# A change to a kernel

A Trainium2 kernel in Tile. Each change is traced through the code before it is run; then its result is given, and at the end why.

## The inputs

From the reference program:

~~~python
D_MODEL = 1024
BATCH = 1
SEQ = 4096
DEPTH = 2
DEC_BATCH = 8
DEC_SEQ = 16
PAST_LEN = 2048
CHUNK = 64
N_A_LAYERS = DEPTH // 2
N_B_LAYERS = DEPTH - N_A_LAYERS
D_RNN = D_MODEL
N_RG_BLOCKS = 4
RG_BLOCK = D_RNN // N_RG_BLOCKS
CONV_WIDTH = 4
RG_C = 8.0
N_HEADS = 16
HEAD_DIM = 64
N_KV_HEADS = 2
GROUP = N_HEADS // N_KV_HEADS
WINDOW = 128
WIN_CHUNKS = WINDOW // CHUNK
EPS = 1e-6
kernel_name = "yoco_rglru_swa_sink_stream_step"
_drawn_inputs = setup_inputs
def setup_inputs(seed: int = 0) -> dict:
    key = jax.random.key(seed)
    ks = iter(jax.random.split(key, 32))
    nrm = lambda shape, scale: jax.random.normal(next(ks), shape, jnp.float32) * scale
    f32 = jnp.float32
    kv_len = min(WINDOW, PAST_LEN)
    u = jax.random.uniform(next(ks), (N_A_LAYERS, D_RNN), f32, 0.9, 0.999)
    a_base = u ** (1.0 / RG_C)
    a_lambda = jnp.log(a_base) - jnp.log1p(-a_base)
    return {
        "x_prompt": nrm((BATCH, SEQ, D_MODEL), 1.0),
        "x_sample": nrm((DEC_BATCH, DEC_SEQ, D_MODEL), 1.0),
        "cache_k": nrm((DEC_BATCH, kv_len, N_KV_HEADS, HEAD_DIM), 1.0),
        "cache_v": nrm((DEC_BATCH, kv_len, N_KV_HEADS, HEAD_DIM), 1.0),
        "state_conv": nrm((N_A_LAYERS, DEC_BATCH, CONV_WIDTH - 1, D_RNN), 1.0),
        "state_rglru": nrm((N_A_LAYERS, DEC_BATCH, D_RNN), 0.5),
        "a_norm": 1.0 + nrm((N_A_LAYERS, D_MODEL), 0.02),
        "a_w_in": nrm((N_A_LAYERS, D_MODEL, 2 * D_RNN), D_MODEL ** -0.5),
        "a_conv_w": nrm((N_A_LAYERS, CONV_WIDTH, D_RNN), CONV_WIDTH ** -0.5),
        "a_conv_b": nrm((N_A_LAYERS, D_RNN), 0.02),
        "a_gate_a_w": nrm((N_A_LAYERS, N_RG_BLOCKS, RG_BLOCK, RG_BLOCK), RG_BLOCK ** -0.5),
        "a_gate_a_b": nrm((N_A_LAYERS, D_RNN), 0.02),
        "a_gate_x_w": nrm((N_A_LAYERS, N_RG_BLOCKS, RG_BLOCK, RG_BLOCK), RG_BLOCK ** -0.5),
        "a_gate_x_b": nrm((N_A_LAYERS, D_RNN), 0.02),
        "a_lambda": a_lambda,
        "a_w_out": nrm((N_A_LAYERS, D_RNN, D_MODEL), D_RNN ** -0.5),
        "kv_norm": 1.0 + nrm((D_MODEL,), 0.02),
        "w_kv": nrm((D_MODEL, 2 * N_KV_HEADS * HEAD_DIM), D_MODEL ** -0.5),
        "k_norm": 1.0 + nrm((HEAD_DIM,), 0.02),
        "b_norm": 1.0 + nrm((N_B_LAYERS, D_MODEL), 0.02),
        "b_w_in": nrm((N_B_LAYERS, D_MODEL, 2 * N_HEADS * HEAD_DIM), D_MODEL ** -0.5),
        "q_norm": 1.0 + nrm((N_B_LAYERS, HEAD_DIM), 0.02),
        "sinks": nrm((N_B_LAYERS, N_HEADS), 0.5),
        "b_w_out": nrm((N_B_LAYERS, N_HEADS * HEAD_DIM, D_MODEL), (N_HEADS * HEAD_DIM) ** -0.5),
    }
def setup_inputs(seed=0):
    import zlib
    import numpy as np
    out = dict(_drawn_inputs(seed))
    spreads = {}
    factors = {'a_norm': 2.806,
     'a_gate_a_b': 8.0,
     'a_gate_x_b': 7.769,
     'kv_norm': 2.813,
     'k_norm': 2.894,
     'b_norm': 8.0,
     'q_norm': 8.0,
     'sinks': 34.256}
    for name, (base, spread) in spreads.items():
        noise = np.random.default_rng([zlib.crc32(name.encode()), seed]).standard_normal(out[name].shape)
        drawn = base * np.exp(spread * noise) if base else spread * noise
        out[name] = __import__('jax').numpy.asarray(drawn.astype(out[name].dtype))
    for name, factor in factors.items():
        out[name] = (out[name] * factor).astype(out[name].dtype)
    return out
~~~

## The kernel

This version passes the check below. Parts that the changes do not touch are left out, as marked.

~~~python
from contextlib import ExitStack
import concourse.bass as bass
import concourse.tile as tile
from concourse import mybir
from concourse.masks import make_identity
from concourse._compat import with_exitstack
F16 = mybir.dt.float16
BF16 = mybir.dt.bfloat16
F32 = mybir.dt.float32
U32 = mybir.dt.uint32
I32 = mybir.dt.int32
AF = mybir.ActivationFunctionType
OP = mybir.AluOpType
AX = mybir.AxisListType.X
PSUM = bass.MemoryType.PSUM
DRAM = bass.MemoryType.DRAM
P = 128
KT = 8
NB = 256
NS = 128
EPS = 1e-6
# ... lines 22 to 26 left out
    def col(self):
        self.ncol = getattr(self, "ncol", 0) + 1
        return self.cols[:, self.ncol - 1:self.ncol]
# ... lines 30 to 37 left out
    nc.vector.tensor_scalar(p.bitcast(U32), p.bitcast(U32), 0x7F800000, None, op0=OP.bitwise_and)
    return p
def rsqrt(e, v, scale, eps, tag):
    nc = e.nc
    w = list(v.shape)
    x = e.sm.tile(w, F32, name="rx" + tag)
    y = e.sm.tile(w, F32, name="ry" + tag)
    t = e.sm.tile(w, F32, name="rt" + tag)
    if isinstance(eps, float):
        nc.vector.tensor_scalar(x, v, scale, eps, op0=OP.mult, op1=OP.add)
    else:
        nc.vector.scalar_tensor_tensor(x, v, scale, eps, op0=OP.mult, op1=OP.add)
    nc.vector.tensor_scalar(t.bitcast(U32), x.bitcast(U32), 1, None, op0=OP.logical_shift_right)
    nc.vector.tensor_scalar(y.bitcast(I32), t.bitcast(I32), -1.0, float(0x5F3759DF), op0=OP.mult, op1=OP.add)
    nc.vector.tensor_scalar(x, x, -0.5, None, op0=OP.mult)
    for _ in range(3):
        nc.vector.tensor_tensor(t, y, y, op=OP.mult)
        nc.vector.tensor_tensor(t, t, x, op=OP.mult)
        nc.vector.scalar_tensor_tensor(y, t, 1.5, y, op0=OP.add, op1=OP.mult)
    return y
def absmax_rows(e, mx, fac, tag):
    m1 = e.sm.tile([P, 1], F32, name="m1" + tag)
    e.nc.vector.tensor_tensor_reduce(mx, mx, fac, scale=1.0, scalar=2.0 ** -100, op0=OP.mult, op1=OP.max, accum_out=m1)
    return m1
def absmax_all(e, m1, tag):
    nc = e.nc
    ps = e.ps_s.tile([P, 512], F32, name="pss")[:, :P]
    nc.tensor.matmul(ps, m1.to_broadcast([P, P]), e.ident, start=True, stop=True)
    m2 = e.sm.tile([P, 1], F32, name="m2" + tag)
    nc.vector.tensor_reduce(m2, ps, axis=AX, op=OP.max)
# ... lines 68 to 71 left out
    nc.vector.tensor_scalar(m.bitcast(U32), m.bitcast(U32), 0x7F800000, None, op0=OP.bitwise_and)
    s = e.sm.tile([P, 1], F32, name="is" + tag)
    nc.vector.tensor_scalar(s.bitcast(I32), m.bitcast(I32), -1.0, float((2 * 127 + 6 + up) << 23), op0=OP.mult, op1=OP.add)
    return s, m
class Prep:
    def __init__(self, e, w, src, ranges, ends, pool, act=()):
# ... lines 78 to 82 left out
        self.raw = [w[:, k + 2] for k in range(n_in)]
# ... lines 84 to 86 left out
        self.src = src[:, n_in:]
        self.mx = e.sm.tile([P, len(ranges)], F32, name=f"mx{len(ranges)}", bufs=2 if len(ranges) < 8 else 3)
# ... lines 89 to 93 left out
        for i, (k, c0, c1) in enumerate(self.ranges):
            if k in pieces and k in self.act:
                junk = e.tmp.tile([P, 512], BF16, name="junk", bufs=1)[:, :c1 - c0]
# ... lines 97 to 115 left out
    def finish(self):
        e, nc, w = self.e, self.e.nc, self.w
        wid = w.shape[2]
        s_, si = e.col(), e.col()
# ... lines 120 to 125 left out
        for i, (k, c0, c1) in enumerate(self.ranges[self.pool:], self.pool):
            r = self.raw[k][:, c0:c1]
            nc.gpsimd.tensor_tensor(r, r, gs[:, i:i + 1].to_broadcast([P, c1 - c0]), op=OP.mult)
        for i, (k, c0, c1) in enumerate(self.ranges):
            f, r = w[:, k].bitcast(F16), self.raw[k][:, c0:c1]
            hi, lo = f[:, c0:c1], f[:, wid + c0:wid + c1]
# ... lines 132 to 138 left out
def part(w, k, a, c0, c1):
    n = w.shape[-1]
    return w[:, k].bitcast(F16)[:, a * n + c0:a * n + c1]
def prep_slot(e, slot, src, fac, facabs, ends, wid=512, pool=6, act=()):
# ... lines 143 to 201 stand in the diff
        pass
def weave(gens, sides):
    i = 0
    for f in sides.get(0, ()):
        f()
    for g in gens:
        for _ in g:
            i += 1
            for f in sides.get(i, ()):
                f()
    return i
def dyn_scale(e, mx, tag):
    nc = e.nc
    with e.tc.high_priority():
        s, p = inv_scale(e, absmax_rows(e, mx, e.one8[:, 0:mx.shape[1]], tag), 13, tag)
    si = e.sm.tile([P, 1], F32, name="di" + tag)
    nc.vector.tensor_scalar(si, p, 2.0 ** -13 / XS, None, op0=OP.mult)
    return s, si
# ... lines 220 to 226 stand in the diff
    nc.scalar.activation(t, t, AF.Exp, scale=-1.0)
    nc.vector.tensor_scalar(z, t, 2.0, None, op0=OP.add)
# ... lines 229 to 233 left out
        nc.vector.tensor_tensor(acc, acc, z2, op=OP.mult)
        nc.vector.tensor_scalar(acc, acc, 1.0 / d, None, op0=OP.add)
    nc.vector.tensor_tensor(acc, acc, z, op=OP.mult)
# ... lines 237 to 250 left out
    e.sstate = e.keep.tile([P, NB], F32, name="sstate")
# ... lines 252 to 265 left out
        setattr(e, nm, e.keep.tile([P, w, KT], F32, name=nm))
# ... lines 267 to 292 left out
    work = e.sm.tile([P, 20], F32, name="pairw")
# ... lines 294 to 317 left out
def a_pair_gates(e, p):
    nc = e.nc
    _, gi = e.prep[p][1].finish()
# ... lines 321 to 325 left out
    e.wO = [prep_slot(e, 5 + o, e.ins["a_w_out"][o], e.one8, e.one8, ends[:, 2 * o:2 * o + 2], act=(0,)[o:]) for o in range(2)]
def a_out_finish(e):
    e.soi = [w.finish()[1] for w in e.wO]
    e.wO = [w.w for w in e.wO]
class BlockA:
    def __init__(self, e, bi):
        self.e, self.bi = e, bi
# ... lines 333 to 381 stand in the diff
        W = e.wA[p]
        ps = e.ps_m.tile([P, 2, NB], F32, name="pm")[:, :, :n]
        for t in range(2):
# ... lines 385 to 397 stand in the diff
            self.hg = [hg[:, 2 * q:2 * q + 2] for q in range(4)]
        js = slice(2 * p, 2 * p + 2)
        px = self.proj(p, 0, mid)
        if self.sample:
# ... lines 402 to 427 left out
        self.st[p] = [xc, xhl]
    def silu(self, p):
        e, n, nc = self.e, self.n, self.e.nc
        pg = self.proj(p, 1)
# ... lines 432 to 435 left out
    def gates(self, p):
# ... lines 437 to 439 left out
        pr = e.ps_g.tile([P, 2, NB], F32, name="pg")[:, :, :n]
        pi = e.ps_g.tile([P, 2, NB], F32, name="pg")[:, :, :n]
        for w_, ps in enumerate((pr, pi)):
            for t in range(2):
                run(mm3(e, ps[:, t], lambda k, a: part(e.gW[p // 2][:, p % 2], w_, a, 256 * k + t * P, 256 * k + t * P + P), lambda k, b: xhl[:, b, k], range(2)))
        tr = e.tmp.tile([P, 2, NB], F32, name="tr", bufs=1)[:, :, :n]
# ... lines 446 to 455 left out
        nc.vector.scalar_tensor_tensor(th, tr, 1.0, th, op0=OP.add, op1=OP.mult)
# ... lines 457 to 478 left out
        hg = self.hg[p]
        for t in range(2):
            j = 2 * p + t
            nc.vector.scalar_tensor_tensor(hg[:, t], h[:, t], e.chg[:, 0, j:j + 1], v[:, t], op0=OP.mult, op1=OP.mult)
        e.anchor = nc.vector.tensor_reduce(self.mx[:, p:p + 1], hg, axis=mybir.AxisListType.XY, op=OP.max,
                                           apply_absolute_value=True), act
    def split(self):
# ... lines 486 to 499 stand in the diff
            nc.scalar.activation(hi, src, AF.Copy, scale=s)
            nc.vector.scalar_tensor_tensor(lo, src, s, hi, op0=OP.mult, op1=OP.subtract)
# ... lines 502 to 543 stand in the diff
        a_pair_gload(e, 1)
    a_pair_gin(e, 0)
    for p in range(4):
        bs.conv(p)
# ... lines 548 to 577 left out
    prev = b0
    wb = b_weights(e)
    for i in range(1, e.nblk):
        b = blocks[i]
        nxt = blocks[i + 1] if i + 1 < e.nblk else None
        first, last = i == 1, nxt is None
# ... lines 584 to 593 left out
        b.silu(0)
        if last:
# ... lines 596 to 603 stand in the diff
        b.silu(1)
        step()
# ... lines 606 to 617 stand in the diff
        if first:
            a_out_finish(e)
        if last:
            e.wG.append(b_fetch(e, "g0", 2))
        b.gates(1)
        step()
        if last:
            e.wKV = b_fetch(e, "kv", "4a")
# ... lines 626 to 652 stand in the diff
                e.store(e.outs["p_conv"], e.hist)
            b.silu(3)
            step()
# ... lines 656 to 688 stand in the diff
def b_eps(e, s, cols):
    nc = e.nc
    t = e.sm.tile([P, 1], F32, name="epst")
    nc.vector.tensor_scalar(t, s, XS, None, op0=OP.mult)
    nc.vector.tensor_tensor(t, t, t, op=OP.mult)
    nc.vector.tensor_scalar(t, t, EPS, None, op0=OP.mult)
    nc.vector.tensor_copy(cols, t.to_broadcast(list(cols.shape)))
def b_group(e, name, src, fac, facabs):
    nc = e.nc
    wid = src.shape[2]
    dst = e.dram.tile([P, KT, wid], F32, name=name)
    def piece(k):
        t = e.tmp.tile([P, 512], F32, name="bw")[:, :wid]
        e.load(t, src[:, k])
        return t
    mx = e.sm.tile([P, KT], F32, name="mx8", bufs=3)
# ... lines 705 to 711 left out
    for _ in range(3):
# ... lines 713 to 716 left out
    s_, si = e.col(), e.col()
# ... lines 718 to 722 left out
        hi, lo = (w.bitcast(F16)[:, a * wid:a * wid + wid] for a in range(2))
        nc.scalar.activation(hi, t, AF.Copy, scale=gs[:, k:k + 1])
# ... lines 725 to 760 left out
    src = e.wb[name]
# ... lines 762 to 767 left out
    store = e.wp.tile([P, 2048], F32, name="w4b")
# ... lines 769 to 784 left out
    nc.vector.tensor_reduce(fm, f, axis=AX, op=OP.max, apply_absolute_value=True)
# ... lines 786 to 803 left out
    e.fcs = k([P, 1])
    nc.vector.tensor_tensor(e.fcs, e.gqc, Fs, op=OP.mult)
# ... lines 806 to 813 left out
    e.vs = k([P, 1])
# ... lines 815 to 817 left out
    nc.vector.tensor_tensor(e.vns, e.vs, e.ukv, op=OP.mult)
# ... lines 819 to 824 left out
    e.oi = []
# ... lines 826 to 832 left out
class BlockB:
    def __init__(self, e, bi, before=None):
        self.e, self.bi = e, bi
        self.sample = bi < 0
        self.n = NS if self.sample else NB
        self.V, self.Q, self.PT, self.hl = {}, {}, {}, None
        self.kT = e.tmp.tile([P, 4, 384], F16, name="kT")
        self.ss, self.kf, self.qf = {}, {}, []
# ... lines 841 to 861 stand in the diff
        x = self.lhs(st)
        yield from mm3(e, ps, lambda k, b: x(k, b), lambda k, a: part(e.wKV, k, a, 0, 256), range(KT))
        kf = e.tmp.tile([P, 2, 64], F32, name="kf")
        nc.scalar.activation(kf, ps[:, 0:128].rearrange("p (h d) -> p h d", d=64), AF.Copy)
        vt = e.tmp.tile([P, 2, 128], F16, name="vt", bufs=4)
        sc = e.vns if self.sample else e.vs12
# ... lines 868 to 877 stand in the diff
        for i in range(2):
            for j in range(2):
                e.load(vx[64 * j:64 * j + 64, i], vt[64 * i:64 * i + 64])
        self.V[st] = vt, vx
        self.kf[st] = kf
    def sums(self, st):
        if st not in self.ss:
            self.ss[st] = self.e.sm.tile([P, 18], F32, name="ss18")
        return self.ss[st]
    def last(self, st):
        return not self.sample and self.bi == self.e.nblk - 1 and st == 1
    def q(self, st, g):
        e, nc = self.e, self.e.nc
        ps = e.ps_m.tile([P, 512], F32, name="pm")
        x = self.lhs(st)
# ... lines 893 to 899 stand in the diff
        if g and not self.sample:
            self.qk_norm(st)
    def qk_norm(self, st):
# ... lines 903 to 907 left out
        if self.sample or self.last(st):
            nc.vector.tensor_tensor(self.ko, kf, e.gk.unsqueeze(1).to_broadcast([P, 2, 64]), op=OP.mult)
            dst = e.outs["s_new" if self.sample else "p_kv"]
# ... lines 911 to 913 left out
        nc.vector.tensor_tensor(kf, kf, fk.unsqueeze(1).to_broadcast([P, 2, 64]), op=OP.mult)
# ... lines 915 to 923 left out
        for g in range(2):
            qf = self.qf.pop(0)
            qh = e.tmp.tile([P, 8, 2, 64], F16, name="qh")
            nc.vector.tensor_tensor(qf, qf, bc(r[:, 8 * g:8 * g + 8], 64), op=OP.mult)
# ... lines 928 to 934 stand in the diff
            nc.sync.dma_start_transpose(out=qr, in_=qh.rearrange("p a b c -> p (a b c)"))
            if self.sample:
                qs = e.tmp.tile([P, 8, 8, 16], F16, name="qT", bufs=4)
                nc.vector.tensor_copy(qs, qr.rearrange("p h (b t) -> p b h t", t=16))
# ... lines 939 to 943 left out
    def gate(self, p):
        e, n, nc = self.e, self.n, self.e.nc
        if p == 0:
            self.sg = e.big.tile([P, KT, NB], F32, name="hg")
        W = e.wG[p // 2]
# ... lines 949 to 955 stand in the diff
        nc.vector.scalar_tensor_tensor(sg, sg, 1.0, ps, op0=OP.add, op1=OP.mult)
    def scores(self, st, c):
        e, nc = self.e, self.e.nc
        k0 = 128 * st + 64 * c
        lo = 0 if st or self.before else 128 - 64 * c
        C = slice(max(lo, 128 - 128 * c), 192 - 128 * c)
        T = slice(max(lo, 64 * c), 128 + 64 * c)
        hi0, loC = (0, 192) if c == 0 else (64, 0)
        self.PT[st, c] = []
        for g in range(2):
            qT = self.Q[st, g].rearrange("p a c y t -> p a c (y t)")
            negm = e.sm.tile([P, 4], F32, name="negm")
            den = e.sm.tile([P, 4], F32, name="den")
# ... lines 969 to 975 stand in the diff
                                         self.kT[:, 2 * g + x, k0 + lo:k0 + 192], start=x == 0, stop=x == 1)
                for y in range(2):
                    j = j2 + y
                    h = 4 * g + j
                    nc.vector.tensor_tensor_reduce(s_[:, y, lo:192], ps[:, y, lo:192], e.bias[:, lo:],
                                                   scale=e.nsf[:, h:h + 1], scalar=e.nsink[:, h:h + 1], op0=OP.add,
                                                   op1=OP.min, accum_out=negm[:, j:j + 1])
                    nc.scalar.activation(s_[:, y, lo:192], s_[:, y, lo:192], AF.Exp, bias=negm[:, j:j + 1], scale=-1.0,
                                         accum_out=den[:, j:j + 1])
# ... lines 985 to 1021 left out
    def split(self, q0, q1):
        e, nc = self.e, self.e.nc
        if self.hl is None:
            self.hl = e.big.tile([P, 2, KT, NB], F16, name="hghl")
        sl = (slice(None), slice(None), slice(q0, q1))
        og, hi = self.sg[sl], self.hl[:, 0][sl]
        nc.scalar.activation(hi, og, AF.Copy)
        nc.gpsimd.tensor_tensor(self.hl[:, 1][sl], og, hi, op=OP.subtract)
    def sample_scores(self, j):
# ... lines 1031 to 1041 stand in the diff
        nc.gpsimd.memset(ph[:, :, 256:384], 0.0)
        yield
# ... lines 1044 to 1050 stand in the diff
                ql = self.Q[0, g][:, b].rearrange("p h t -> p (h t)")
                for h in range(2):
# ... lines 1053 to 1055 left out
            for g in range(2):
                nc.vector.tensor_tensor_reduce(s2[:, g], ps[:, g, 0:144], e.bias_s[:, g], scale=e.nsfs[:, g:g + 1],
                                               scalar=e.nsink_s[:, g:g + 1], op0=OP.add, op1=OP.min,
                                               accum_out=negm[:, g:g + 1])
# ... lines 1060 to 1072 left out
    def sample_values(self, j):
# ... lines 1074 to 1088 left out
            return
        pv = po.rearrange("p b (i t) -> p b i t", t=16)
# ... lines 1091 to 1108 stand in the diff
    d = e.sm.tile(w, F32, name=f"d{w[1]}")
    r = e.sm.tile(w, F32, name=f"ri{w[1]}")
    nc.vector.tensor_tensor(d, negm, nsink, op=OP.subtract)
    nc.scalar.activation(d, d, AF.Exp)
    nc.vector.tensor_tensor(d, d, den, op=OP.add)
    nc.vector.tensor_scalar(d, d, 2.0 ** -10, None, op0=OP.mult)
    nc.vector.reciprocal(r, d)
    return r
# ... lines 1117 to 1125 stand in the diff
    tail.split()
    with after(e, bs.loaded):
        e.store(e.outs["p_h"], e.carry)
    run(bs.kv(0))
    run(bs.q(0, 1))
    bs.qk_norm(0)
    e.wOb = []
# ... lines 1133 to 1139 left out
    run(bs.gate(1))
    step(0)
    step(1)
    run(bs.gate(2))
# ... lines 1144 to 1150 stand in the diff
    tail.out(3)
    step(1, 2)
    bs.sample_values(0)
# ... lines 1154 to 1156 left out
    last, nxt = None, b0
    for i in range(e.nblk + 1):
        b = nxt
        nxt = BlockB(e, i + 1, b) if i + 1 < e.nblk else None
        sides = {}
        at = lambda i, f: sides.setdefault(i, []).append(f)
        def score_at(gen, first, step, n=4):
            for j in range(n):
                at(int(first + step * j), lambda: next(gen, None))
        def value_at(blk, u, pos):
            at(pos, lambda: blk.values(*u))
            at(pos, lambda: blk.split(P * u[0] + 64 * u[1], P * u[0] + 64 * u[1] + 64))
# ... lines 1169 to 1175 stand in the diff
            value_at(last, (1, 0), 8)
            value_at(last, (1, 1), 20)
        else:
            at(5, lambda: step(2))
# ... lines 1180 to 1186 left out
        if nxt:
# ... lines 1188 to 1190 left out
            value_at(b, (0, 1), 50)
        else:
            for j, u in enumerate(units):
                score_at(b.scores(*u), 22 + 8 * j, 2)
# ... lines 1195 to 1207 stand in the diff
@with_exitstack
def tile_kernel(ctx, tc, ins, outs):
    nc = tc.nc
    e = Env()
    e.nc, e.tc, e.ins, e.outs = nc, tc, ins, outs
    e.nblk = ins["xp"].shape[0]
    pool = lambda name, bufs, **k: ctx.enter_context(tc.tile_pool(name=name, bufs=bufs, **k))
    e.keep = pool("keep", 1)
    e.sm = pool("sm", 2)
    e.wp = pool("wp", 1)
    e.big = pool("big", 1)
    e.dram = pool("dram", 1, space=DRAM)
# ... lines 1220 to 1227 stand in the diff
    make_identity(nc, e.ident)
    nc.vector.tensor_scalar(e.ident, e.ident, XS, None, op0=OP.mult)
# ... lines 1230 to 1247 stand in the diff
        layer_b(e, prev, tail)
def pack(inputs):
    import numpy as np
    g = {k: np.asarray(v) for k, v in inputs.items()}
    c = np.ascontiguousarray
# ... lines 1253 to 1260 stand in the diff
    r["a_gates"] = c(wg.transpose(1, 3, 0, 2, 4).reshape(4, P, 2, 512))
    r["a_w_out"] = c(g["a_w_out"][0].reshape(KT, P, 2, 512).transpose(2, 1, 0, 3))
# ... lines 1263 to 1267 left out
    bw = g["b_w_in"][0]
# ... lines 1269 to 1281 left out
    ps = f(16) * f(2) ** (np.arange(1, 17) // 2).astype(f)
    sl = (slopes * ps).astype(f)
    same = lambda a: np.broadcast_to(a[None], (P, a.size))
    pair = lambda a: np.repeat(a.reshape(8, 2).T, 64, 0)
# ... lines 1286 to 1289 left out
    bias_s = -sl.reshape(2, 8).T[:, None, :, None] * ds[None, :, None, :]
    sinks = g["sinks"][0]
    r["b_consts"] = c(np.concatenate([
        same(g["q_norm"][0]), same(g["k_norm"]), same(np.append(ps, np.ones(2, f))), pair(-1 / ps), bias, pair(sinks),
# ... lines 1294 to 1308 stand in the diff
    s = np.concatenate([old, new], 2)
    return (c(yp), c(ys), c(pkv[0]), c(pkv[1]), c(chan(o["p_conv"])[None, None]), c(chan(o["p_h"])[None, None]),
            c(s[0]), c(s[1]), c(chan(o["s_conv"])[None]), c(chan(o["s_h"])[None]))
def kernel(**inputs):
# ... lines 1313 to 1316 left out
    ins = {n: nc.dram_tensor(f"in_{n}_dram", a.shape, mybir.dt.from_np(a.dtype), kind="ExternalInput").ap()
           for n, a in packed.items()}
    shapes = out_shapes(packed["xp"].shape[0])
    outs = {n: nc.dram_tensor(f"out_{n}_dram", s, F32, kind="ExternalOutput").ap() for n, s in shapes.items()}
# ... lines 1321 to 1324 left out
~~~

## The check

Each version is built for the chip and then run in the instruction-level simulator with its race detector on. The run must end, and the outputs must be finite and agree with the reference within bounds. A version can fail by a data race, a semaphore race, a deadlock, NaN or inf, wrong values, a read of memory that it has not written, or a refusal by the build. The simulator fills memory that was never written with NaN and refuses most reads of bytes that still belong to an earlier tile. Tile gives a tile its slot at its first write; tiles of one tag take their slots in the order in which the code first writes them, while other ready work may be reordered; a deadlock over slots is found when the kernel is built.

## Change 1, to the kernel above

~~~diff
--- before.py
+++ after.py
@@ -143,59 +143,34 @@
     w = e.wp.tile([P, KT, wid], F32, name=f"w{slot}")
     p = Prep(e, w, src, [(k, 0, wid) for k in range(KT)], ends, pool, act)
     return p.factors(fac, facabs) if ends is not None else p
-def col_sums(e, sq, n, ss_ps):
-    nc = e.nc
-    for st in range(n // P):
-        for i, q in enumerate(sq):
-            nc.tensor.matmul(ss_ps[:, st:st + 1], q[:, st * P:(st + 1) * P], e.ones, start=i == 0, stop=i == len(sq) - 1)
-def add_squares(e, acc, x, n):
-    nc = e.nc
-    q = e.tmp.tile([P, 2, NB], F32, name="sq" if acc is not None else e.t_acc, bufs=2 if acc is not None else e.b_acc)[:, :, :n]
-    nc.gpsimd.tensor_tensor(q, x, x, op=OP.mult)
-    if acc is None:
-        return q
-    nc.gpsimd.tensor_tensor(acc, acc, q, op=OP.add)
-    return acc
-def fold(e, acc, n, one=None):
-    if one is None:
-        one = e.tmp.tile([P, NB], F32, name=e.t_one, bufs=e.b_one)[:, :n]
-    e.nc.gpsimd.tensor_tensor(one, acc[:, 0], acc[:, 1], op=OP.add)
-    return one
-def sum_squares(e, xts, n):
-    acc = None
-    for x in xts:
-        acc = add_squares(e, acc, x, n)
-    return fold(e, acc, n)
-def rstd_of(e, sq, n, out):
-    nc = e.nc
-    ps = e.ps_s.tile([P, 512], F32, name="pss")
-    col_sums(e, sq, n, ps)
-    nc.vector.tensor_copy(out, rsqrt(e, ps[:, :n // P], 1.0, EPS, "x"))
-def bcast_rows(e, r, n):
-    nc = e.nc
-    ps = e.ps_s.tile([P, 512], F32, name="pss")
-    for st in range(n // P):
-        nc.tensor.matmul(ps[:, st * P:(st + 1) * P], r[:, st:st + 1].to_broadcast([P, P]), e.ident, start=True, stop=True)
-    sb = e.tmp.tile([P, NB], F32, name="Rb", bufs=1)[:, :n]
-    nc.scalar.activation(sb, ps[:, :n], AF.Copy)
-    return sb
-def normed(e, xts, R, n):
-    nc = e.nc
-    out = []
-    for x in xts:
-        t = e.tmp.tile([P, 2, NB], F32, name="sq")[:, :, :n]
-        nc.gpsimd.tensor_tensor(t, x, R.unsqueeze(1).to_broadcast([P, 2, n]), op=OP.mult)
-        hl = e.tmp.tile([P, 2, 2, NB], F16, name="xn", bufs=e.n_xn)
-        nc.scalar.activation(hl[:, 0, :, :n], t, AF.Copy)
-        e.xn_lo.tensor_tensor(hl[:, 1, :, :n], t, hl[:, 0, :, :n], op=OP.subtract)
-        out.append(hl)
-    return out
-def mm3(e, ps, w, x, ks):
+def rstd_of(e, a, b, out):
+    nc = e.nc
+    w = list(out.shape)
+    x, y, t = (e.sm.tile(w, F32, name=f"r{c}n{w[1]}", bufs=2 if w[1] < 4 else 1) for c in "xyt")
+    if b is None:
+        nc.vector.tensor_scalar(x, a, 1024 * EPS, None, op0=OP.add)
+    else:
+        nc.vector.scalar_tensor_tensor(x, a, 1024 * EPS, b, op0=OP.add, op1=OP.add)
+    nc.vector.tensor_scalar(t.bitcast(U32), x.bitcast(U32), 1, None, op0=OP.logical_shift_right)
+    nc.vector.tensor_scalar(y.bitcast(I32), t.bitcast(I32), -1.0, float(0x5F3759DF + (11 << 23)), op0=OP.mult, op1=OP.add)
+    nc.vector.tensor_scalar(x, x, -0.5 * 2.0 ** -22, None, op0=OP.mult)
+    for i in range(3):
+        nc.vector.tensor_tensor(t, y, y, op=OP.mult)
+        nc.vector.tensor_tensor(t, t, x, op=OP.mult)
+        last = nc.vector.scalar_tensor_tensor(out if i == 2 else y, t, 1.5, y, op0=OP.add, op1=OP.mult)
+    return last
+def pair_rows(e, x, r, hi, lo):
+    e.nc.scalar.activation(hi, x, AF.Copy, scale=r)
+    e.nc.vector.scalar_tensor_tensor(lo, x, r, hi, op0=OP.mult, op1=OP.subtract)
+def squares(e, x, out):
+    junk = e.tmp.tile([P, 512], BF16, name="junk", bufs=1)
+    e.nc.scalar.activation(junk, x, AF.Square, accum_out=out)
+def mm3(e, ps, w, x, ks, every=None):
     nc = e.nc
     for i, k in enumerate(ks):
         for j, (a, b) in enumerate(PASSES):
             nc.tensor.matmul(ps, w(k, a), x(k, b), start=(i == 0 and j == 0), stop=(i == len(ks) - 1 and j == 2))
-        if i % (2 if ps.shape[-1] > NB else 4) == (1 if ps.shape[-1] > NB else 3):
+        if (i + 1) % (every or (2 if ps.shape[-1] > NB else 4)) == 0:
             yield
 def run(gen):
     for _ in gen:
@@ -220,7 +195,7 @@
 def a_weights_head(e):
     nc = e.nc
     v = e.vec
-    work = e.tmp.tile([P, NB], F32, name="ssum", bufs=1)
+    work = e.tmp.tile([P, 2, NB], F32, name="tr", bufs=1).rearrange("p a b -> p (a b)")
     t, z, z2, acc = (work[:, KT * i:KT * i + KT] for i in range(4))
     lam = v[:, V_LAM]
     nc.scalar.activation(t, lam, AF.Abs)
@@ -333,49 +308,31 @@
         self.sample = bi < 0
         self.n = NS if self.sample else NB
         self.st = {}
-        self.acc = self.half = None
+        self.col = 2 * e.nblk if self.sample else 2 * bi
         self.src = e.ins["xs"] if self.sample else e.ins["xp"][bi]
-    def load_x(self, p):
+    def load(self):
         e = self.e
-        t = e.tmp.tile([P, 2, NB], F32, name="xt", bufs=e.n_xt)[:, :, :self.n]
-        e.load(t, self.src[:, 2 * p:2 * p + 2, :])
-        return t
-    def load(self, early=False):
-        e, n = self.e, self.n
-        if early and self.sample:
-            x = e.big.tile([P, KT, NB], F32, name="hg")[:, :, :n]
-            self.x = [x[:, 2 * p:2 * p + 2] for p in range(4)]
-            for h in range(2):
-                e.load(x[:, 4 * h:4 * h + 4], self.src[:, 4 * h:4 * h + 4])
-        else:
-            self.x = [self.load_x(p) for p in range(4)]
-        if not early:
-            self.sq = sum_squares(e, self.x, n)
-    def rstd(self, early=False):
-        e, n, nc = self.e, self.n, self.e.nc
-        self.r = e.sm.tile([P, 2], F32, name="r0")
-        if not early:
-            rstd_of(e, [self.sq], n, self.r[:, :n // P])
-            return
-        ps = [e.ps_g.tile([P, 512], F32, name="pg") for _ in range(n // P)]
-        for p in range(4):
-            q = e.tmp.tile([P, 2, NB], F32, name="sq")[:, :, :n]
-            if self.sample:
-                nc.scalar.activation(q, self.x[p], AF.Square)
-            else:
-                nc.gpsimd.tensor_tensor(q, self.x[p], self.x[p], op=OP.mult)
-            for t in range(2):
-                for st in range(n // P):
-                    nc.tensor.matmul(ps[st][:, 0:1], q[:, t, st * P:(st + 1) * P], e.ones, start=p == 0 and t == 0,
-                                     stop=p == 3 and t == 1)
-        with e.tc.high_priority():
-            for st in range(n // P):
-                nc.vector.tensor_copy(self.r[:, st:st + 1], ps[st][:, 0:1])
-            r = self.r[:, :n // P]
-            self.ready = nc.vector.tensor_copy(r, rsqrt(e, r, 1.0, EPS, "x"))
+        self.x = [e.tmp.tile([P, 1024], F32, name="xt", bufs=2) for _ in range(self.n // P)]
+        for st, x in enumerate(self.x):
+            e.load(x, self.src[st])
+    def rstd(self):
+        e, w = self.e, self.n // P
+        self.r = e.sm.tile([P, 2], F32, name="r0")[:, :w]
+        ss = e.sm.tile([P, 2], F32, name="ss0")[:, :w]
+        self.xp = []
+        for st, x in enumerate(self.x):
+            hi = e.tmp.tile([P, 1024], F16, name="xp", bufs=3)
+            self.xp.append(hi)
+            e.nc.scalar.activation(hi.bitcast(BF16), x, AF.Square, accum_out=ss[:, st:st + 1])
+        self.ready = rstd_of(e, ss, None, self.r)
     def norm(self):
-        e, n = self.e, self.n
-        self.xn = normed(e, self.x, bcast_rows(e, self.r, n), n)
+        e, nc = self.e, self.e.nc
+        self.xn = e.tmp.tile([P, 2, KT, NB], F16, name="xn", bufs=2)
+        for st, x in enumerate(self.x):
+            hi, lo = self.xp[st], e.tmp.tile([P, 1024], F16, name="xp", bufs=3)
+            pair_rows(e, x, self.r[:, st:st + 1], hi, lo)
+            for a, t in enumerate((hi, lo)):
+                nc.sync.dma_start_transpose(out=self.xn[:, a, :, st * P:(st + 1) * P], in_=t)
         self.mx = e.sm.tile([P, 4], F32, name="amax")
     def proj(self, p, half, mid=None):
         e, n = self.e, self.n
@@ -385,13 +342,13 @@
             if t and mid:
                 mid()
             c = 2 * half + t
-            run(mm3(e, ps[:, t], lambda k, a: part(W, k, a, c * P, c * P + P), lambda k, b: self.xn[k // 2][:, b, k % 2, :n],
+            run(mm3(e, ps[:, t], lambda k, a: part(W, k, a, c * P, c * P + P), lambda k, b: self.xn[:, b, k, :n],
                 range(KT)))
         return ps
     def conv(self, p, mid=None):
         e, n, nc = self.e, self.n, self.e.nc
         if p == 0 and self.sample:
-            hg = [e.tmp.tile([P, 2, NB], F32, name="xt", bufs=e.n_xt).rearrange("p a (b c) -> p (a b) c", b=2) for _ in range(2)]
+            hg = [e.tmp.tile([P, 512], F32, name="bw").rearrange("p (b c) -> p b c", b=4) for _ in range(2)]
             self.hg = [hg[q // 2][:, q % 2 * 2:q % 2 * 2 + 2] for q in range(4)]
         elif p == 0:
             hg = e.big.tile([P, KT, NB], F32, name="hg")
@@ -486,14 +443,11 @@
         e, n, nc = self.e, self.n, self.e.nc
         s, si = dyn_scale(e, self.mx, "h")
         if self.sample:
-            h = [e.tmp.tile([P, 2, 2, NB], F16, name="xn", bufs=e.n_xn).rearrange("p a b c -> p a (b c)") for _ in range(2)]
-            h = [t.rearrange("p a (k n) -> p a k n", k=4) for t in h]
-            self.hl = [[h[k // 4][:, x, k % 4] for k in range(KT)] for x in range(2)]
-            pair = lambda p, x: h[p // 2][:, x, p % 2 * 2:p % 2 * 2 + 2]
+            h = e.tmp.tile([P, 2, KT, NB], F16, name="xn", bufs=2)
         else:
             h = e.big.tile([P, 2, KT, NB], F16, name="hghl")
-            self.hl = [[h[:, x, k] for k in range(KT)] for x in range(2)]
-            pair = lambda p, x: h[:, x, 2 * p:2 * p + 2]
+        self.hl = h
+        pair = lambda p, x: h[:, x, 2 * p:2 * p + 2, :n]
         for p in range(4):
             src = self.hg[p]
             hi, lo = (pair(p, x) for x in range(2))
@@ -502,42 +456,35 @@
         self.inv = e.sm.tile([P, 2], F32, name="oinv")
         for o in range(2):
             nc.vector.tensor_tensor(self.inv[:, o:o + 1], si, e.soi[o], op=OP.mult)
-    def out(self, o):
-        e, n, nc, hl = self.e, self.n, self.e.nc, self.hl
-        ps = e.ps_m.tile([P, 2, NB], F32, name="pm")[:, :, :n]
-        W = e.wO[o // 2]
-        for t in range(2):
-            c = (o % 2) * 2 + t
-            run(mm3(e, ps[:, t], lambda k, a: part(W, k, a, c * P, c * P + P), lambda k, b: hl[b][k],
-                range(KT)))
-        x = self.load_x(o)
-        dve = nc.vector.scalar_tensor_tensor(x, ps, self.inv[:, o // 2:o // 2 + 1], x, op0=OP.mult, op1=OP.add)
+    def out(self, u):
+        e, nc, h = self.e, self.e.nc, self.hl
+        st, o = divmod(u, 2)
+        if st * P >= self.n:
+            return
+        ps = e.ps_m.tile([P, 512], F32, name="pm")
+        W = e.wO[o]
+        run(mm3(e, ps, lambda k, a: h[:, a, k, st * P:(st + 1) * P], lambda k, b: part(W, k, b, 0, 512), range(KT)))
+        x = e.tmp.tile([P, 512], F32, name=e.t_res, bufs=e.b_res)
+        e.load(x, self.src[st, :, 512 * o:512 * o + 512])
+        dve = nc.vector.scalar_tensor_tensor(x, ps, self.inv[:, o:o + 1], x, op0=OP.mult, op1=OP.add)
         e.anchor = dve, e.anchor[1]
-        e.store(e.x1[self.bi][:, 2 * o:2 * o + 2, :], x)
-        self.acc = add_squares(e, self.acc, x, n)
-        if o == 3:
-            self.acc = fold(e, self.acc, n)
-    def half_sum(self):
-        e = self.e
-        self.half = fold(e, self.acc, self.n, e.sstate)
-        self.acc = None
-    def rstd1(self):
-        e, n = self.e, self.n
-        c = e.nblk * 2 if self.sample else 2 * self.bi
-        rstd_of(e, [self.acc] if self.half is None else [self.half, self.acc], n, e.r1[:, c:c + n // P])
+        e.store(e.x1[self.bi][st, :, 512 * o:512 * o + 512], x)
+        squares(e, x, e.r1s[:, o, self.col + st:self.col + st + 1])
+def rstd1(e, c0, c1):
+    rstd_of(e, e.r1s[:, 0, c0:c1], e.r1s[:, 1, c0:c1], e.r1[:, c0:c1])
 def layer_a(e):
     bs = BlockA(e, -1)
     blocks = [BlockA(e, i) for i in range(e.nblk)]
     b0 = blocks[0]
-    bs.load(True)
-    bs.rstd(True)
+    bs.load()
+    bs.rstd()
     bs.norm()
     a_weights_head(e)
     with after(e, bs.ready):
         a_pair_load(e, 0)
-    b0.load(True)
+    b0.load()
     a_pair_in(e, 0)
-    b0.rstd(True)
+    b0.rstd()
     with after(e, b0.ready):
         a_pair_gload(e, 0)
         a_pair_load(e, 1)
@@ -596,8 +543,9 @@
             e.wQ.append(b_fetch(e, "q0", 0))
         step()
         prev.gates(3)
-        if i == 2:
-            b0.rstd1()
+        if nxt:
+            nxt.load()
+            nxt.rstd()
         step()
         b.conv(1, step)
         step()
@@ -606,12 +554,12 @@
         if last:
             e.wQ.append(b_fetch(e, "q1", 1))
         b.gates(0)
+        if nxt:
+            nxt.norm()
         step()
         b.conv(2, step)
         if not first:
             prev.split()
-        if nxt:
-            nxt.load()
         step()
         b.silu(2)
         step()
@@ -626,27 +574,19 @@
         if first:
             bs.split()
             b.conv(3)
-            nxt.rstd()
             b.silu(3)
             prev.split()
-            for o in range(4):
+            for o in range(2):
                 bs.out(o)
             for o in range(4):
                 prev.out(o)
-                if o == 0:
-                    nxt.norm()
-                if o == 1:
-                    bs.rstd1()
+            rstd1(e, 2 * e.nblk, 2 * e.nblk + 1)
             b.gates(2)
             cache_load(e)
         else:
             for o in range(1 if last else 4):
                 prev.out(o)
                 step()
-                if o == 1 and nxt:
-                    nxt.rstd()
-            if nxt:
-                nxt.norm()
             b.conv(3, step)
             step()
             if last:
@@ -656,33 +596,31 @@
             if last:
                 e.wG.append(b_fetch(e, "g1", 3))
                 break
-            prev.rstd1()
             b.gates(2)
             step()
             if i == 3:
                 cache_max(e)
         prev = b
+    rstd1(e, 0, 2 * e.nblk - 4)
     b.gates(2)
     prev.out(1)
     b.gates(3)
-    prev.half_sum()
     return prev, b
 def cache_load(e):
     nc = e.nc
-    mx = e.sm.tile([P, 6], F32, name="mxc", bufs=1)
-    for i in range(6):
-        t = e.tmp.tile([P, 2, NB], F32, name="sq")
-        if i < 4:
-            e.load(t, e.ins["cache_kT"][:, 2 * i:2 * i + 2])
+    mx = e.sm.tile([P, 3], F32, name="mxc", bufs=1)
+    for i in range(3):
+        t = e.tmp.tile([P, 1024], F32, name="xt", bufs=2)
+        if i < 2:
+            e.load(t.rearrange("p (b k) -> p b k", b=4), e.ins["cache_kT"][:, 4 * i:4 * i + 4])
         else:
-            j = i - 4
-            e.load(t, e.ins["cache_vT"][:, 4 * j:4 * j + 4].rearrange("p (a b) d -> p a (b d)", a=2))
-        nc.vector.tensor_reduce(mx[:, i:i + 1], t, axis=mybir.AxisListType.XY, op=OP.max, apply_absolute_value=True)
+            e.load(t.rearrange("p (b d) -> p b d", b=8), e.ins["cache_vT"])
+        nc.vector.tensor_reduce(mx[:, i:i + 1], t, axis=AX, op=OP.max, apply_absolute_value=True)
     e.gqc, e.mk, e.mv = e.col(), e.col(), e.col()
     nc.vector.tensor_scalar(e.gqc, e.vec[:, V_QN, 0:1], 0.125, None, op0=OP.mult)
     gqa = e.sm.tile([P, 1], F32, name="gqa", bufs=1)
     nc.scalar.activation(gqa, e.gqc, AF.Abs)
-    e.mc = [absmax_rows(e, mx[:, 0:4], gqa.to_broadcast([P, 4]), "c"), absmax_rows(e, mx[:, 4:6], e.one8[:, 0:2], "c")]
+    e.mc = [absmax_rows(e, mx[:, 0:2], gqa.to_broadcast([P, 2]), "c"), absmax_rows(e, mx[:, 2:3], e.one8[:, 0:1], "c")]
 def cache_max(e):
     for c, m in zip((e.mk, e.mv), e.mc):
         e.nc.vector.tensor_scalar(c, absmax_all(e, m, "c"), 1.0 / XS, None, op0=OP.mult)
@@ -841,21 +779,24 @@
         self.before, self.after = before, None
         if before:
             before.after = self
-    def load_x(self, p, c0=0, c1=None):
+    def load_x(self, st, o):
         e = self.e
-        c1 = c1 or self.n
-        t = e.tmp.tile([P, 2, NB], F32, name="xt", bufs=e.n_xt)[:, :, :c1 - c0]
-        self.loaded = e.load(t, e.x1[self.bi][:, 2 * p:2 * p + 2, c0:c1])
+        t = e.tmp.tile([P, 512], F32, name="xt", bufs=e.b_res)
+        self.loaded = e.load(t, e.x1[self.bi][st, :, 512 * o:512 * o + 512])
         return t
-    def load(self):
-        self.x = [self.load_x(p) for p in range(4)]
     def norm(self):
-        e, n = self.e, self.n
-        c = 2 * e.nblk if self.sample else 2 * self.bi
-        R = bcast_rows(e, e.r1[:, c:c + n // P], n)
-        self.xn = normed(e, self.x, R, n)
+        e, nc = self.e, self.e.nc
+        col = 2 * e.nblk if self.sample else 2 * self.bi
+        self.xn = e.tmp.tile([P, 2, KT, NB], F16, name="xn", bufs=1)
+        for st in range(self.n // P):
+            for o in range(2):
+                x = self.load_x(st, o)
+                xp = e.tmp.tile([P, 2, 512], F16, name="xp")
+                pair_rows(e, x, e.r1[:, col + st:col + st + 1], xp[:, 0], xp[:, 1])
+                for a in range(2):
+                    nc.sync.dma_start_transpose(out=self.xn[:, a, 4 * o:4 * o + 4, st * P:(st + 1) * P], in_=xp[:, a])
     def lhs(self, st):
-        return lambda k, a: self.xn[k // 2][:, a, k % 2, st * P:(st + 1) * P]
+        return lambda k, a: self.xn[:, a, k, st * P:(st + 1) * P]
     def kv(self, st):
         e, nc = self.e, self.e.nc
         ps = e.ps_m.tile([P, 512], F32, name="pm")[:, :256]
@@ -868,10 +809,10 @@
         nc.scalar.activation(vt[:, 0], ps[:, 128:256], AF.Copy, scale=sc)
         nc.vector.scalar_tensor_tensor(vt[:, 1], ps[:, 128:256], sc, vt[:, 0], op0=OP.mult, op1=OP.subtract)
         if self.sample or self.last(st):
-            kvo = e.tmp.tile([P, NB], F32, name="Rb", bufs=1)
+            kvo = e.tmp.tile([P, NB], F32, name="kvo", bufs=1)
             self.ko, self.vo = kvo[:, 0:128].rearrange("p (h d) -> p h d", d=64), kvo[:, 128:256]
             nc.vector.tensor_scalar(self.vo, ps[:, 128:256], e.ukv, None, op0=OP.mult)
-        sq = e.tmp.tile([P, 2, NB], F32, name="sq")[:, 0, 0:128].rearrange("p (h d) -> p h d", d=64)
+        sq = e.tmp.tile([P, 2, NB], F32, name="sq", bufs=1)[:, 0, 0:128].rearrange("p (h d) -> p h d", d=64)
         nc.gpsimd.tensor_tensor(sq, kf, kf, op=OP.mult)
         nc.vector.tensor_reduce(self.sums(st)[:, 16:18], sq, axis=AX, op=OP.add)
         vx = e.tmp.tile([P, 2, 2, 128], F16, name="vx", bufs=4)
@@ -893,7 +834,7 @@
         yield from mm3(e, ps, lambda k, b: x(k, b), lambda k, a: part(e.wQ[g], k, a, 0, 512), range(KT))
         qf = e.tmp.tile([P, 8, 64], F32, name="qf")
         nc.scalar.activation(qf, ps.rearrange("p (h d) -> p h d", d=64), AF.Copy)
-        sq = e.tmp.tile([P, 2, NB], F32, name="sq").rearrange("p a (h d) -> p (a h) d", d=64)
+        sq = e.tmp.tile([P, 2, NB], F32, name="sq", bufs=1).rearrange("p a (h d) -> p (a h) d", d=64)
         nc.gpsimd.tensor_tensor(sq, qf, qf, op=OP.mult)
         nc.vector.tensor_reduce(self.sums(st)[:, 8 * g:8 * g + 8], sq, axis=AX, op=OP.add)
         self.qf.append(qf)
@@ -928,7 +869,7 @@
             nc.scalar.activation(qh[:, :, 0], qf, AF.Copy)
             nc.gpsimd.tensor_tensor(qh[:, :, 1], qf, qh[:, :, 0], op=OP.subtract)
             if self.sample or not self.before:
-                qr = e.tmp.tile([P, 2, NB], F32, name="sq").rearrange("p a b -> p (a b)").bitcast(F16)
+                qr = e.tmp.tile([P, 2, NB], F32, name="sq", bufs=1).rearrange("p a b -> p (a b)").bitcast(F16)
             else:
                 qr = e.tmp.tile([P, 2, 2, 384], F16, name="cc", bufs=1).rearrange("p a b c -> p (a b c)")[:, 0:KT * P]
             qr = qr.rearrange("p (a b) -> p a b", b=P)
@@ -949,7 +890,7 @@
         ps = e.ps_m.tile([P, 2, NB], F32, name="pm")[:, :, :n]
         for t in range(2):
             c = (p % 2) * 2 + t
-            yield from mm3(e, ps[:, t], lambda k, a: part(W, k, a, c * P, c * P + P), lambda k, b: self.xn[k // 2][:, b, k % 2, :n],
+            yield from mm3(e, ps[:, t], lambda k, a: part(W, k, a, c * P, c * P + P), lambda k, b: self.xn[:, b, k, :n],
                 range(KT))
         sg = self.sg[:, 2 * p:2 * p + 2, :n]
         nc.scalar.activation(sg, ps, AF.Tanh, scale=e.bsg[p // 2])
@@ -969,7 +910,7 @@
             ss = []
             for j2 in (0, 2):
                 ps = e.ps_a.tile([P, 2, 256], F32, name="pa")
-                s_ = e.tmp.tile([P, 2, 256], F32, name="s", bufs=4)
+                s_ = e.tmp.tile([P, 2, 192], F32, name="s", bufs=4)
                 for y in range(2):
                     for x in range(2):
                         nc.tensor.matmul(ps[:, y, lo:192], qT[:, j2 + y, c],
@@ -1031,11 +972,11 @@
         e, nc = self.e, self.e.nc
         kT = self.kT[:, :, P:2 * P]
         c_ = e.tmp.tile([P, 2, 2, 384], F16, name="cc", bufs=1) if j % 2 else e.cc0
-        raw = e.tmp.tile([P, 2, 256], F32, name="s", bufs=4)
+        raw = e.tmp.tile([P, 2, 256], F32, name="sq", bufs=1)
         e.load(raw, e.ins["cache_kT"][:, 2 * j:2 * j + 2])
-        rv = e.tmp.tile([P, 2, 256], F32, name="s", bufs=4)
-        e.load(rv[:, :, 0:128], e.ins["cache_vT"][:, 2 * j:2 * j + 2])
-        for src, x0, x1, f in ((raw, 0, 256, e.fcs), (rv[:, :, 0:128], 256, 384, e.vs)):
+        rv = e.tmp.tile([P, 2, 192], F32, name="s", bufs=4)[:, :, 0:128]
+        e.load(rv, e.ins["cache_vT"][:, 2 * j:2 * j + 2])
+        for src, x0, x1, f in ((raw, 0, 256, e.fcs), (rv, 256, 384, e.vs)):
             nc.scalar.activation(c_[:, :, 0, x0:x1], src, AF.Copy, scale=f)
             nc.vector.scalar_tensor_tensor(c_[:, :, 1, x0:x1], src, f, c_[:, :, 0, x0:x1], op0=OP.mult, op1=OP.subtract)
         ph = e.tmp.tile([P, 4, 384], F16, name="ph")
@@ -1044,7 +985,7 @@
         for x in range(2):
             b = 2 * j + x
             ps = e.ps_a.tile([P, 2, 256], F32, name="pa")
-            s2 = e.tmp.tile([P, 2, 256], F32, name="s", bufs=4)[:, :, 0:144]
+            s2 = e.tmp.tile([P, 2, 192], F32, name="s", bufs=4)[:, :, 0:144]
             negm = e.sm.tile([P, 2], F32, name="negms")
             den = e.sm.tile([P, 2], F32, name="dens")
             for g in range(2):
@@ -1091,18 +1032,19 @@
         for i in range(KT):
             og = self.sg[:, i, 32 * (j - 1):32 * (j + 1)].rearrange("p (b t) -> p b t", t=16)
             nc.vector.scalar_tensor_tensor(og, pv[:, :, i], OGS, og, op0=OP.mult, op1=OP.mult)
-    def out(self, o, c0=0, c1=None):
+    def out(self, u):
         e, nc, hl = self.e, self.e.nc, self.hl
-        c1 = c1 or self.n
+        st, o = divmod(u, 2)
+        if st * P >= self.n:
+            return
         dst = e.outs["ys"] if self.sample else e.outs["yp"][self.bi]
-        ps = e.ps_m.tile([P, 2, NB], F32, name="pm")[:, :, :c1 - c0]
-        W = e.wOb[o // 2]
-        for t in range(2):
-            c = (o % 2) * 2 + t
-            yield from mm3(e, ps[:, t], lambda k, a: part(W, k, a, c * P, c * P + P), lambda k, b: hl[:, b, k, c0:c1], range(KT))
-        x = self.load_x(o, c0, c1)
-        nc.vector.scalar_tensor_tensor(x, ps, e.oi[o // 2][self.sample], x, op0=OP.mult, op1=OP.add)
-        e.store(dst[:, 2 * o:2 * o + 2, c0:c1], x)
+        ps = e.ps_m.tile([P, 512], F32, name="pm")
+        W = e.wOb[o]
+        yield from mm3(e, ps, lambda k, a: hl[:, a, k, st * P:(st + 1) * P], lambda k, b: part(W, k, b, 0, 512), range(KT),
+                       1 if self.sample else 2)
+        x = self.load_x(st, o)
+        nc.vector.scalar_tensor_tensor(x, ps, e.oi[o][self.sample], x, op0=OP.mult, op1=OP.add)
+        e.store(dst[st, :, 512 * o:512 * o + 512], x)
 def softmax_inv(e, negm, nsink, den):
     nc = e.nc
     w = list(den.shape)
@@ -1117,9 +1059,8 @@
 def layer_b(e, prev, tail):
     e.store(e.outs["s_old"], e.ins["cache_tail"])
     bs = BlockB(e, -1)
-    bs.load()
+    bs.norm()
     b_consts(e, bs.loaded)
-    bs.norm()
     prev.out(2)
     prev.out(3)
     run(bs.q(0, 0))
@@ -1144,7 +1085,6 @@
     step(0, 2)
     run(bs.gate(3))
     b0 = BlockB(e, 0)
-    b0.load()
     b0.norm()
     tail.out(2)
     step(1)
@@ -1169,7 +1109,7 @@
         if b is None:
             value_at(last, (1, 0), 0)
             value_at(last, (1, 1), 10)
-            weave([last.out(o, P * st, P * st + P) for st in range(2) for o in range(4)], sides)
+            weave([last.out(u) for u in range(4)], sides)
             break
         if last is not None:
             score_at(last.scores(1, 1), 0, 3)
@@ -1195,13 +1135,11 @@
             value_at(b, (0, 0), 38)
             value_at(b, (0, 1), 45)
         if nxt:
-            at(36, nxt.load)
             at(36, nxt.norm)
         dense = [b.kv(0), b.kv(1)] + [b.q(st, g) for st in range(2) for g in range(2)]
         old = last or bs
         if last is None:
-            at(2, prev.rstd1)
-            at(6, tail.rstd1)
+            at(6, lambda: rstd1(e, 2 * e.nblk - 4, 2 * e.nblk))
             at(19, lambda: bs.split(0, NS))
         weave(dense + [b.gate(p) for p in range(4)] + [old.out(o) for o in range(4)], sides)
         last = b
@@ -1220,8 +1158,6 @@
     e.load = lambda o, i: nc.sync.dma_start(o, i)
     e.store = lambda o, i: nc.sync.dma_start(o, i)
     e.cols = e.keep.tile([P, 96], F32, name="cols")
-    e.ones = e.col()
-    nc.vector.memset(e.ones, 1.0 / 1024)
     e.one8 = e.keep.tile([P, KT], F32, name="one8")
     nc.vector.memset(e.one8, 1.0)
     e.ident = e.keep.tile([P, P], F32, name="ident")
@@ -1230,18 +1166,17 @@
     e.vec = e.keep.tile([P, 12, KT], F32, name="vec")
     nc.sync.dma_start(e.vec, ins["vecs"])
     e.r1 = e.keep.tile([P, 2 * e.nblk + 1], F32, name="r1")
-    e.x1 = {b: e.dram.tile([P, KT, NB if b >= 0 else NS], F32, name=f"x1_{b}") for b in range(-1, e.nblk)}
+    e.r1s = e.keep.tile([P, 2, 2 * e.nblk + 1], F32, name="r1s")
+    e.x1 = {b: e.dram.tile([2 if b >= 0 else 1, P, 1024], F32, name=f"x1_{b}") for b in range(-1, e.nblk)}
     ctx.enter_context(tc.manual_schedule(engines={mybir.EngineType.PE}))
     with ExitStack() as a:
-        e.n_xt, e.n_xn, e.xn_lo = 6, 8, nc.vector
-        e.t_acc, e.b_acc, e.t_one, e.b_one = "sr", 1, "ssum", 1
+        e.t_res, e.b_res = "xr", 2
         e.tmp = a.enter_context(tc.tile_pool(name="tmpa", bufs=2))
         psum = lambda name, bufs: a.enter_context(tc.tile_pool(name=name, bufs=bufs, space=PSUM))
         e.ps_m, e.ps_g, e.ps_s = psum("psm", 5), psum("psg", 2), psum("pss", 1)
         prev, tail = layer_a(e)
     with ExitStack() as b:
-        e.n_xt, e.n_xn, e.xn_lo = 4, 4, nc.gpsimd
-        e.t_acc, e.b_acc, e.t_one, e.b_one = "s", 4, "s", 4
+        e.t_res, e.b_res = "xt", 3
         e.tmp = b.enter_context(tc.tile_pool(name="tmpb", bufs=2, reuse_waits="tile"))
         psum = lambda name, bufs: b.enter_context(tc.tile_pool(name=name, bufs=bufs, space=PSUM, reuse_waits="tile"))
         e.ps_m, e.ps_a, e.ps_v, e.ps_s = psum("psm", 3), psum("psa", 2), psum("psv", 2), psum("psb", 1)
@@ -1253,8 +1188,8 @@
     r = {}
     xp = g["x_prompt"][0]
     nb = xp.shape[0] // NB
-    r["xp"] = c(xp.reshape(nb, NB, KT, P).transpose(0, 3, 2, 1))
-    r["xs"] = c(g["x_sample"].reshape(NS, KT, P).transpose(2, 1, 0))
+    r["xp"] = c(xp.reshape(nb, 2, P, 1024))
+    r["xs"] = c(g["x_sample"].reshape(1, P, 1024))
     w = g["a_w_in"][0].reshape(KT, P, 2, 4, 256)
     r["a_w_in"] = c(w.transpose(3, 1, 0, 2, 4).reshape(4, P, KT, 512))
     wg = np.stack([g["a_gate_a_w"][0], g["a_gate_x_w"][0]], 0).reshape(2, 4, 2, P, 256)
@@ -1294,15 +1229,15 @@
         group(-1 / ps), bias_s.reshape(P, 288), group(sinks)], 1).astype(f))
     return r
 def out_shapes(nb):
-    return {"yp": (nb, P, KT, NB), "ys": (P, KT, NS), "p_kv": (P, 2, 2, 64), "s_new": (P, 2, 2, 64),
+    return {"yp": (nb, 2, P, 1024), "ys": (1, P, 1024), "p_kv": (P, 2, 2, 64), "s_new": (P, 2, 2, 64),
             "s_old": (2, 8, 112 * 128), "p_conv": (P, KT, 3), "p_h": (P, KT), "s_conv": (P, KT, 8, 3), "s_h": (P, KT, 8)}
 def unpack(o):
     import numpy as np
     c = np.ascontiguousarray
     chan = lambda a: a.transpose(*range(2, a.ndim), 1, 0).reshape(*a.shape[2:], 1024)
     nb = o["yp"].shape[0]
-    yp = o["yp"].transpose(0, 3, 2, 1).reshape(1, nb * NB, 1024)
-    ys = o["ys"].transpose(2, 1, 0).reshape(8, 16, 1024)
+    yp = o["yp"].reshape(1, nb * NB, 1024)
+    ys = o["ys"].reshape(8, 16, 1024)
     pkv = o["p_kv"].transpose(1, 0, 2, 3)[:, None]
     old = o["s_old"].reshape(2, 8, 112, 2, 64)
     new = o["s_new"].transpose(1, 0, 2, 3).reshape(2, 8, 16, 2, 64)
~~~

### Trace

1. Hunks in the diff's order.
   - `col_sums`…`normed` go. `rstd_of`, `pair_rows` and `squares` come, and `mm3` gains `every`.
   - `a_weights_head`: scratch moves from "ssum" to "tr".
   - BlockA load/rstd/norm: token-major tiles "xt" [P,1024] F32 ×2, "xp" F16 ×3, and one "xn" [P,2,8,256] F16 ×2 filled by DMA transposes.
   - `conv`: the sample's `hg` moves to tag "bw".
   - `split`: the sample's `h` becomes one "xn" tile.
   - BlockA `out(u)`: token-major, [P,512] bank, residual tag `t_res`, sums in `r1s`. `rstd1` is now a function.
   - `layer_a`: `nxt.load/rstd/norm` move earlier. `cache_load` uses three "xt" tiles.
   - BlockB: `load_x`, `norm`, `lhs`, "kvo", "sq" bufs 1, "s" 192 wide, `out(u)` with `every`.
   - `layer_b`: load calls go, the last `weave` has four generators, `rstd1` is one side.
   - Setup, pack and unpack: `r1s`, `x1` and outputs become token-major.

2. Is the new rsqrt right? With S the sum of squares, x = S + 1024·EPS and the wanted rstd is 32/sqrt(x). Adding 11<<23 to the magic constant multiplies the seed by 2^11, and `-0.5 * 2.0 ** -22` cancels that inside Newton. The result is 2^11/sqrt(x) = 64·rstd. The old path multiplied by `e.ident`, which is scaled by XS. `inv_scale` adds 6 to the exponent to cancel an `absmax_all` taken through that same ident, so XS = 2^6. The scales agree. The integer constant is 1689737695, below 2^31.

3. Does the transpose put channels where the weights expect them? `dma_start_transpose` of [128,1024] F16 into [P,8,128] is the form already used for `qr`: out[p,k,t] = in[t,128k+p]. The weights are reshaped (KT,P), so row p of k is channel 128k+p. The dtype is 2-byte, the partition count is a multiple of 16, and the destination is SBUF. All printed transposes issue from `nc.sync`, one stream. The Trainium skill's DMA page describes corruption only between different transposing streams, so that hazard is absent.

4. The "xp" ring in A, 3 slots. For b0: hi0, hi1, lo0 fill it, and lo1 takes a slot when block half 0's transposes finish. Nothing before those transposes needs lo1. Square writes `hi.bitcast(BF16)`, then `pair_rows` overwrites `hi`; both are tracked writes to one tile.

5. The "xn" ring in A, 2 slots. bs, b0, b1 take slots 0, 1, 0. At i=1 `nxt.norm()` (b2) takes slot 1 from b0, then `bs.split()` wants a third tile while `b.conv(3)` and `b.silu(3)` of b1 are still to come. Is that a cycle? The split writes are on ACT and DVE and wait for PE reads of b1's xn. Those matmuls and their evacuations do not read bs's `h`, and `bs.out` is behind them on PE. Other ready work may go ahead, so these lines hold no cycle.

6. The sample's `hg` in "bw" (2 slots), made in `bs.conv(0)`, lives until `bs.split` at i=1. `b_group` also uses "bw". If a `step()` at i=1 put a `b_group` matmul on PE before `b.conv(3)`, it would wait for bw, which waits for `bs.split`, which waits for `b.silu(3)`, later on PE. The body of `step` is left out, so this stays open.

7. Space per partition, known tags. A before: 12288+16384+4096+2048+1024+1024 = 36864. A after: xt 8192, xp 6144, xn 16384, xr 4096 = 34816, plus 4096 if a left-out line keeps "sq". B before: xt 8192, xn 8192, sq 4096, Rb 1024, s 8192 = 29696. B after: 6144+8192+4096+1024+2048+6144, with junk 1024, = 28672. Growth is small or negative. PSUM pools are unchanged.

8. BlockA `out`. u=0..3 gives (st,o) = (0,0),(0,1),(1,0),(1,1). The sample gets u=0,1. One [P,512] F32 output is 2048 B, one bank. `a_w_out` is packed in halves of 512, matching `512 * o`. The partition is now a token, so `self.inv` must be equal over partitions; dynamic scales come from `absmax_all`, which broadcasts. `rstd1` columns: sample at 2·nblk, 0..27 after the loop, 28..31 at side 6. Blocks 14 and 15 own 28..31, and b0 reads column 0 onward, already written.

9. BlockB `out` and `weave` in a normal trip. `mm3` yields when `(i + 1) % every == 0`. With every=2 and KT=8 that is 4 yields per generator, 16 for four. For the sample, every=1 gives 8+8+0+0 = 16. The old form gave 2·2·4 = 16. These outs follow `dense` and the gates, and `value_at(last, (1, 0), 8)` and `(1, 1), 20` land inside that earlier work: six dense generators give 6·4 = 24 for q alone, plus kv. The outputs are safe there.

10. The last trip, i = nblk, `b is None`. Sides: `value_at(last, (1, 0), 0)` and `value_at(last, (1, 1), 10)`. Each runs `blk.values(*u)` and `blk.split(P * u[0] + 64 * u[1], ...)`, so (1,1) writes `hl` columns 192:256 at count 10. Before the change, the generators were `last.out(o, P * st, ...)` with st=0 first: 4 generators × 2 halves × 2 yields = 16 counts before any st=1 matmul. Count 10 was early enough.

11. The same count after the change. `last.out(0)`: counts 1–4. `last.out(1)`: counts 5–8. Both have st=0 and read columns 0:128. `last.out(2)` has st=1, o=0. Its k=0,1 matmuls are traced before count 9, and k=2,3 before count 10. Each has `hl[:, a, k, st * P:(st + 1) * P]`, columns 128:256, as its stationary operand. Only then does the side at 10 run `values(1,1)` and `split(192, 256)`.

12. Could something else have filled 192:256 first? `self.hl` is made on the block's first split as a fresh "hghl" tile from `e.big` (bufs 1). Earlier splits of this block cover 0:64, 64:128 (sides 38 and 45 of the previous trip) and 128:192 (side 0). The fourth quarter has no other writer in the printed scheduling. Dependencies follow program order, so no edge makes the matmuls wait for a later split; that split is instead held behind them as a write after read. The 12 matmuls of k=0..3 read bytes this tile never wrote, holding an earlier block's `hghl` data.

13. Weighing. Step 11 occurs on every schedule, since PE order is manual and the matmuls are traced before their data. The open "bw" cycle of step 6 would come earlier, at the build, but needs an unseen line. The forecast is a refused read in the last block's output projection, of `hl` columns 192:256 not yet written; without the refusal it would be wrong values in the last 128 prompt rows.

Verdict before the run: it reads memory that it has not written, or goes out of bounds (chance of passing: 4 in 100).

### Result

The version read memory that it had not written, or went out of bounds.

~~~text
RuntimeError: Attempt to read data for sbuf tensor hghl_32878 (id: 3277) accessed memory that's potentially conflicting with
  - hghl_31865 (line 966, id: 3167)
~~~

## Trying a fix

Step 12, with the counts of step 11, found this fault: hghl_32878 (id 3277) is the last block's `hl`, hghl_31865 (id 3167, line 966) the earlier tile whose bytes it holds. The last-quarter split must precede `last.out(2)`; the other trips' splits precede their reads.

~~~diff
--- before.py
+++ after.py
@@ -1109,5 +1109,5 @@
         if b is None:
             value_at(last, (1, 0), 0)
-            value_at(last, (1, 1), 10)
+            value_at(last, (1, 1), 8)
             weave([last.out(u) for u in range(4)], sides)
             break
~~~

Count 8 is the last yield of `last.out(1)`, so `values(1, 1)` and its split are traced before the first matmul of `last.out(2)`, which then waits for columns 192:256. Work only moves two counts earlier: no tile or slot is added, and the scores were likely finished in the trip before. The main remaining risk is wrong values that the stopped run could not show, or a race; the order itself looks safe. Chance of passing: 85 in 100.

The patched version passed the check.

The run confirms that position 8 suffices: the check ends with the split traced ahead of the first `out(2)` matmul. This cures the fault and adds only the order that the data needs. It gives up the interleaving of four k steps of `last.out(2)` ahead of `values(1, 1)`; the rest of the change stays. That the scores of `(1, 1)` were traced in the trip before rests on `units`, whose definition is left out. The patched version was not run on a chip.

## Why change 1 failed

The deciding rule comes from the code's trace order and Tile's tracking: a read depends only on writes traced before it. A later split waits behind the read. Before the change, sixteen counts of st = 0 work stood ahead of any st = 1 read, which protected position 10. A chip would be harmed too: by the code, those matmuls would take the earlier block's values (not run).

The trace in hindsight. Steps 10 to 12 decided it, and their counts hold. Two steps contain false numbers.

Step 9, "six dense generators give 6·4 = 24 for q alone": `dense` holds four `q` generators, 16 counts, and two `kv` of width 256 with 2 counts each, 20 in all. Count 20 still precedes the outs, which follow 16 gate counts.

Step 13, "wrong values in the last 128 prompt rows": the output partition is the token, so columns 192:256 touch only the last 64 rows.

Step 6 was left open over the unseen `step`; the build produced a program, so that deadlock did not occur. The same holds for step 5. XS = 2^6 in step 2 is inferred, its definition being left out; the patched version keeps these scales and passes.

To carry over. When interleaved generators are regrouped, for instance from four generators per token half to two, recount the yields before the first read of each region and compare them with every fixed side position that writes it, above all in the last trip.
